# A change to a kernel

A Trainium2 kernel in Tile. Each change is traced through the code before it is run; then its result is given, and at the end why.

## The inputs

From the reference program:

~~~python
D_MODEL = 1024
BATCH = 1
SEQ = 1024
DEPTH = 2
DEC_BATCH = 8
DEC_SEQ = 8
PAST_LEN = 4096
PAGE_SIZE = 128
HEAD_DIM = 64
N_HEADS = 8
N_KV_HEADS = 2
KV_WIDTH = N_KV_HEADS * HEAD_DIM
WINDOW = 128
ATTN_BLOCK = 128
ROPE_THETA = 500000.0
ROPE_DIMS = HEAD_DIM // 4
ATTN_WIDTH = N_HEADS * HEAD_DIM
GMLP_WIDTH = D_MODEL - ATTN_WIDTH
GMLP_GROUPS = 4
GMLP_GW = GMLP_WIDTH // GMLP_GROUPS
CHUNK = 128
MIX_WIDTH = ATTN_WIDTH + GMLP_WIDTH
IN_WIDTH = ATTN_WIDTH + 2 * KV_WIDTH + 2 * GMLP_WIDTH
IN_SPLITS = (ATTN_WIDTH, ATTN_WIDTH + KV_WIDTH, ATTN_WIDTH + 2 * KV_WIDTH,
             ATTN_WIDTH + 2 * KV_WIDTH + GMLP_WIDTH)
D_FF = 2816
CONV_W = 3
EPS = 1e-6
NEG = -1e30
kernel_name = 'hymba_swa_sink_gmlp_convffn_adaln_step'
_drawn_inputs = setup_inputs
def setup_inputs(seed: int = 0) -> dict:
    key = jax.random.key(seed)
    ks = jax.random.split(key, 32)
    f32 = jnp.float32
    nrm = lambda k, shape, s: jax.random.normal(k, shape, f32) * s
    return {
        'x_prompt': nrm(ks[0], (BATCH, SEQ, D_MODEL), 1.0),
        'x_sample': nrm(ks[1], (DEC_BATCH, DEC_SEQ, D_MODEL), 1.0),
        'cache_k': nrm(ks[2], (DEPTH, DEC_BATCH, WINDOW, N_KV_HEADS, HEAD_DIM), 1.0),
        'cache_v': nrm(ks[3], (DEPTH, DEC_BATCH, WINDOW, N_KV_HEADS, HEAD_DIM), 1.0),
        'cache_conv': nrm(ks[4], (DEPTH, DEC_BATCH, CONV_W - 1, 2 * D_FF), 1.0),
        'c_prompt': nrm(ks[5], (BATCH, D_MODEL), 1.0),
        'c_sample': nrm(ks[6], (DEC_BATCH, D_MODEL), 1.0),
        'w_ada': nrm(ks[7], (DEPTH, D_MODEL, 6 * D_MODEL), 0.5 * D_MODEL ** -0.5),
        'b_ada': nrm(ks[8], (DEPTH, 6 * D_MODEL), 0.02),
        'g_attn': 1.0 + nrm(ks[9], (DEPTH, D_MODEL), 0.02),
        'w_in': nrm(ks[10], (DEPTH, D_MODEL, IN_WIDTH), D_MODEL ** -0.5),
        'g_q': 1.0 + nrm(ks[11], (DEPTH, HEAD_DIM), 0.02),
        'g_k': 1.0 + nrm(ks[12], (DEPTH, HEAD_DIM), 0.02),
        'sinks': nrm(ks[13], (DEPTH, N_HEADS), 1.0),
        'ln_g': 1.0 + nrm(ks[14], (DEPTH, GMLP_GROUPS, GMLP_GW), 0.02),
        'ln_b': nrm(ks[15], (DEPTH, GMLP_GROUPS, GMLP_GW), 0.02),
        'w_s': nrm(ks[16], (DEPTH, GMLP_GROUPS, CHUNK, CHUNK), CHUNK ** -0.5),
        'b_s': 1.0 + nrm(ks[17], (DEPTH, GMLP_GROUPS, CHUNK), 0.1),
        'w_out': nrm(ks[18], (DEPTH, MIX_WIDTH, D_MODEL), MIX_WIDTH ** -0.5),
        'g_ffn': 1.0 + nrm(ks[19], (DEPTH, D_MODEL), 0.02),
        'w_ffn_in': nrm(ks[20], (DEPTH, D_MODEL, 2 * D_FF), D_MODEL ** -0.5),
        'conv_w': nrm(ks[21], (DEPTH, CONV_W, 2 * D_FF), CONV_W ** -0.5),
        'conv_b': nrm(ks[22], (DEPTH, 2 * D_FF), 0.02),
        'w_ffn_out': nrm(ks[23], (DEPTH, D_FF, D_MODEL), D_FF ** -0.5),
    }
def setup_inputs(seed=0):
    import zlib
    import numpy as np
    out = dict(_drawn_inputs(seed))
    spreads = {}
    factors = {'g_q': 8.0,
     'g_k': 8.427,
     'sinks': 64.0,
     'ln_g': 8.213,
     'ln_b': 8.169,
     'g_ffn': 2.93,
     'conv_b': 7.014}
    for name, (base, spread) in spreads.items():
        noise = np.random.default_rng([zlib.crc32(name.encode()), seed]).standard_normal(out[name].shape)
        drawn = base * np.exp(spread * noise) if base else spread * noise
        out[name] = __import__('jax').numpy.asarray(drawn.astype(out[name].dtype))
    for name, factor in factors.items():
        out[name] = (out[name] * factor).astype(out[name].dtype)
    return out
~~~

## The kernel

This version passes the check below. Parts that the changes do not touch are left out, as marked.

~~~python
from contextlib import ExitStack
import concourse.bass as bass
import concourse.tile as tile
from concourse import mybir
from concourse._compat import with_exitstack
F32 = mybir.dt.float32
F32R = mybir.dt.float32r
I32 = mybir.dt.int32
AF = mybir.ActivationFunctionType
ALU = mybir.AluOpType
AX = mybir.AxisListType
PSUM = bass.MemoryType.PSUM
DRAM = bass.MemoryType.DRAM
P = 128
D = 1024
KD = D // P
NP = 1024
NSEQ = 8
DT = 8
NS = NSEQ * DT
T = NP + NS
DEPTH = 2
HD = 64
DFF = 2816
NF = DFF // P
NCH = 2 * NF
EPS = 1e-6
NEG = -1e30
MAGIC = float(0x5F3759DF)
THIRDS = ((0, 384), (384, 384), (768, 320))
NT = 9
U_ZV, U_ZU, U_QKV, U_O, U_FI, U_FO = 0, 4, 8, 14, 22, 66
NUNIT = 88
C_ID, C_ONE, C_CUR, C_MCUR, C_MPRV, C_BLK, C_COS, C_SIN = 0, 128, 256, 384, 512, 640, 704, 848
NCST = 992
L_BADA, L_GA, L_GF, L_CW, L_CB, L_GQ, L_GK, L_SINK, L_SINKS = 0, 48, 56, 64, 196, 240, 304, 368, 376
NLC = 380
@with_exitstack
def hybrid_decoder_kernel(
    ctx: ExitStack,
    tc: tile.TileContext,
    x_t, w, w_ada, c_t, cst, lc, ws, ln, bs, cache_k, cache_v, smask, halo,
    y, o_kp, o_vp, o_cp, o_ks, o_vs, o_g, o_cs,
):
    nc = tc.nc
    cp = ctx.enter_context(tc.tile_pool(name="cp", bufs=1))
    wp = ctx.enter_context(tc.tile_pool(name="wp", bufs=1))
    hp = ctx.enter_context(tc.tile_pool(name="hp", bufs=1))
    bp = ctx.enter_context(tc.tile_pool(name="bp", bufs=1))
    sp = ctx.enter_context(tc.tile_pool(name="sp", bufs=2))
    ps = ctx.enter_context(tc.tile_pool(name="ps", bufs=4, space=PSUM))
    dp = ctx.enter_context(tc.tile_pool(name="dp", bufs=1, space=DRAM))
    NB = 18
    def big(shape, dt, nm):
        return bp.tile(shape, dt, tag="b", name=nm, bufs=NB)
    def bank(tag, nm):
        return ps.tile([P, 512], F32, tag=tag, name=nm, bufs=4)
    def after(inst, prev):
        tc.add_manual_dep(
            inst.ins, prev.ins.name,
            mybir.DependencyInfo(mybir.DependencyClass.NoSync, mybir.DependencyReason.DATA),
            reason="issue order")
    cs = cp.tile([P, NCST], F32, name="cs")
    ident = cs[:, C_ID:C_ID + P]
    ones = cs[:, C_ONE:C_ONE + P]
# ... lines 66 to 69 left out
    cact = cp.tile([P, KD, 32], F32, name="cact")
# ... lines 71 to 74 left out
    mods = {}
    def load_lc(l):
        lcs[l] = cp.tile([P, NLC], F32, tag="lc", name=f"lc{l}", bufs=2)
        nc.sync.dma_start(out=lcs[l], in_=lc[l])
        mods[l] = cp.tile([P, 48, 9], F32, tag="mod", name=f"mod{l}", bufs=2)
    def ada(l, q, use_big=False):
        pm = bank("at", f"ada{l}{q}")
        for k in range(KD):
            if use_big:
                raw = big([P, 1024], F32, f"rb{l}{q}{k}")
            else:
                raw = wp.tile([P, 1024], F32, tag="raw", name=f"ra{l}{q}{k}", bufs=2)
            nc.sync.dma_start(out=raw, in_=w_ada[l, q, k])
            for j in range(4):
                nc.tensor.matmul(pm[32 * j:32 * j + 32, :256], lhsT=cact[:, k, :],
                                 rhs=raw[:, 256 * j:256 * j + 256],
                                 start=(k == 0), stop=(k == KD - 1))
        sb = sp.tile([P, 256], F32, tag="adasb", name=f"adasb{l}{q}", bufs=1)
        nc.vector.tensor_copy(sb, pm[:, :256])
        pt = bank("at", f"adat{l}{q}")
        for i in range(2):
            nc.tensor.transpose(pt[:, i * P:(i + 1) * P], sb[:, i * P:(i + 1) * P], ident)
        out = mods[l][:, 8 * q:8 * q + 8, :].rearrange("p (j i) t -> p i j t", i=2)
        src = pt[:, :256].rearrange("p (i j t) -> p i j t", i=2, j=4)[:, :, :, :9]
        b = lcs[l][:, L_BADA + 8 * q:L_BADA + 8 * q + 8].rearrange("p (j i) -> p i j", i=2)
        for i in range(2):
            nc.vector.tensor_tensor(out=out[:, i], in0=src[:, i],
                                    in1=b[:, i].unsqueeze(2).to_broadcast([P, 4, 9]), op=ALU.add)
    def unit(l, u):
        raw = wp.tile([P, 1024], F32, tag="raw", name=f"r{l}_{u}", bufs=2)
        nc.sync.dma_start(out=raw, in_=w[l, u])
        wh = wp.tile([P, 1024], F32R, tag="wh", name=f"wh{l}_{u}", bufs=6)
        wl = wp.tile([P, 1024], F32R, tag="wl", name=f"wl{l}_{u}", bufs=6)
        nc.scalar.activation(out=wh, in_=raw, func=AF.Copy)
        nc.vector.tensor_tensor(out=wl, in0=raw, in1=wh.bitcast(F32), op=ALU.subtract)
        return wh, wl
    def rsq(out, x, n, nm):
        y0 = sp.tile([P, n], F32, tag=f"ry{n}", name=f"ry{nm}", bufs=1)
        t0 = sp.tile([P, n], F32, tag=f"rt{n}", name=f"rt{nm}", bufs=1)
        nc.vector.tensor_scalar(out=y0.bitcast(I32), in0=x.bitcast(I32), scalar1=1, scalar2=None,
                                op0=ALU.logical_shift_right)
        nc.vector.tensor_scalar(out=y0.bitcast(I32), in0=y0.bitcast(I32), scalar1=-1.0, scalar2=MAGIC,
                                op0=ALU.mult, op1=ALU.add)
        for i in range(3):
            nc.vector.tensor_tensor(out=t0, in0=y0, in1=y0, op=ALU.mult)
            nc.vector.scalar_tensor_tensor(out=t0, in0=t0, scalar=-0.5, in1=x, op0=ALU.mult, op1=ALU.mult)
            nc.vector.scalar_tensor_tensor(out=out if i == 2 else y0, in0=t0, scalar=1.5, in1=y0,
                                           op0=ALU.add, op1=ALU.mult)
    def split(h, lo, x):
        nc.scalar.activation(out=h, in_=x, func=AF.Copy)
        nc.vector.tensor_tensor(out=lo, in0=x, in1=h.bitcast(F32), op=ALU.subtract)
    def h_tiles(t, nm):
        n = THIRDS[t][1]
        tag = "2" if t == 2 else ""
        bufs = 1 if t == 2 else 2
        hh = hp.tile([P, KD, n], F32R, tag="hh" + tag, name=f"hh{nm}{t}", bufs=bufs)
        hl = hp.tile([P, KD, n], F32R, tag="hl" + tag, name=f"hl{nm}{t}", bufs=bufs)
        return hh, hl
    def square_add(acc, xm, t, m, nm):
        o, n = THIRDS[t]
        if m == 0:
            nc.scalar.activation(out=acc[:, o:o + n], in_=xm[:, o:o + n], func=AF.Square)
        else:
            sq = sp.tile([P, 384], F32, tag="nsq", name=f"nsq{nm}{t}{m}", bufs=2)
            nc.scalar.activation(out=sq[:, :n], in_=xm[:, o:o + n], func=AF.Square)
            nc.vector.tensor_tensor(out=acc[:, o:o + n], in0=acc[:, o:o + n], in1=sq[:, :n], op=ALU.add)
    def norm(l, t, xs, acc, goff, qsh, qsc, nm):
        o, n = THIRDS[t]
        A = norm_scale(l, goff, qsc, nm) if t == 0 else norm_a[0]
        norm_a[0] = A
        sh = mods[l][:, 8 * qsh:8 * qsh + 8, :]
        pt = bank("at", f"nrm{nm}{t}")
        nj = (n + P - 1) // P
        ms = sp.tile([P, 3], F32, tag="ms", name=f"ms{nm}{t}")
        rr = sp.tile([P, 3], F32, tag="rr", name=f"rr{nm}{t}")
        for j in range(nj):
            m = min(P, n - j * P)
            nc.tensor.matmul(pt[:m, j:j + 1], lhsT=acc[:, o + j * P:o + j * P + m], rhs=ones[:, :1],
                             start=True, stop=True)
        if n < nj * P:
            nc.vector.memset(ms, 1.0)
            nc.vector.tensor_scalar(out=ms[:, :nj - 1], in0=pt[:, :nj - 1], scalar1=1.0 / D, scalar2=EPS,
                                    op0=ALU.mult, op1=ALU.add)
            m = n - (nj - 1) * P
            nc.vector.tensor_scalar(out=ms[:m, nj - 1:nj], in0=pt[:m, nj - 1:nj], scalar1=1.0 / D,
                                    scalar2=EPS, op0=ALU.mult, op1=ALU.add)
        else:
            nc.vector.tensor_scalar(out=ms, in0=pt[:, :nj], scalar1=1.0 / D, scalar2=EPS,
                                    op0=ALU.mult, op1=ALU.add)
        rsq(rr, ms, 3, f"n{nm}{t}")
        rb = bank("at", f"nrb{nm}{t}")
        for j in range(nj):
            m = min(P, n - j * P)
            dg = sp.tile([P, P], F32, tag="dg", name=f"dg{nm}{t}{j}", bufs=2)
            nc.vector.tensor_scalar(out=dg, in0=ident, scalar1=rr[:, j:j + 1], scalar2=None, op0=ALU.mult)
            nc.tensor.matmul(rb[:, j * P:j * P + m], lhsT=ones, rhs=dg[:, :m], start=True, stop=True)
        hh, hl = h_tiles(t, nm)
        np_ = min(n, NP - o)
        for k in range(KD):
            hf = big([P, 384], F32, f"hf{nm}{t}{k}")
            nc.vector.tensor_tensor(out=hf[:, :n], in0=xs[k][:, o:o + n], in1=rb[:, :n], op=ALU.mult)
            nc.vector.tensor_scalar(out=hf[:, :np_], in0=hf[:, :np_], scalar1=A[:, k, :1],
                                    scalar2=sh[:, k, :1], op0=ALU.mult, op1=ALU.add)
            if np_ < n:
                v = hf[:, np_:n].rearrange("p (s i) -> p s i", i=DT)
                nc.vector.tensor_tensor(out=v, in0=v, in1=A[:, k, 1:].unsqueeze(2).to_broadcast([P, NSEQ, DT]),
                                        op=ALU.mult)
                nc.vector.tensor_tensor(out=v, in0=v, in1=sh[:, k, 1:].unsqueeze(2).to_broadcast([P, NSEQ, DT]),
                                        op=ALU.add)
            split(hh[:, k, :], hl[:, k, :], hf[:, :n])
        return hh, hl
    norm_a = [None]
    def norm_scale(l, goff, qsc, nm):
        A = sp.tile([P, KD, 9], F32, tag="A", name=f"A{nm}", bufs=2)
        nc.vector.scalar_tensor_tensor(
            out=A, in0=mods[l][:, 8 * qsc:8 * qsc + 8, :], scalar=1.0,
            in1=lcs[l][:, goff:goff + 8].unsqueeze(2).to_broadcast([P, KD, 9]), op0=ALU.add, op1=ALU.mult)
        return A
    def residual(l, t, xm, pt, q, m, nm):
        o, n = THIRDS[t]
        g = mods[l][:, 8 * q + m, :]
        np_ = min(n, NP - o)
        nc.vector.scalar_tensor_tensor(out=xm[:, o:o + np_], in0=pt[:, :np_], scalar=g[:, :1],
                                       in1=xm[:, o:o + np_], op0=ALU.mult, op1=ALU.add)
        if np_ < n:
            tmp = sp.tile([P, NSEQ, DT], F32, tag="res", name=f"res{nm}{m}")
            nc.vector.tensor_tensor(out=tmp, in0=pt[:, np_:n].rearrange("p (s i) -> p s i", i=DT),
                                    in1=g[:, 1:].unsqueeze(2).to_broadcast([P, NSEQ, DT]), op=ALU.mult)
            xv = xm[:, NP:].rearrange("p (s i) -> p s i", i=DT)
            nc.vector.tensor_tensor(out=xv, in0=xv, in1=tmp, op=ALU.add)
    def mm3(pt, lh, ll, rh, rl, first, last):
        nc.tensor.matmul(pt, lhsT=lh, rhs=rh, start=first, stop=False)
        nc.tensor.matmul(pt, lhsT=lh, rhs=rl, start=False, stop=False)
        nc.tensor.matmul(pt, lhsT=ll, rhs=rh, start=False, stop=last)
    def chunk3(pts, wh, wl, k, rh, rl, first, last, thirds=(0, 1, 2)):
        for lhsT, r, f, e in ((wh, rh, first, False), (wh, rl, False, False), (wl, rh, False, last)):
            for t in thirds:
                n = THIRDS[t][1]
                nc.tensor.matmul(pts[t][:, :n], lhsT=lhsT, rhs=r[t][:, k, :], start=f, stop=e)
    tags = ["mm", "at"]
    load_lc(0)
    xs = []
    for m in range(KD):
        xm = big([P, T], F32, f"x0_{m}")
        nc.sync.dma_start(out=xm, in_=x_t[m])
        xs.append(xm)
    ada(0, 1, True)
    ada(0, 0, True)
    acc = big([P, T], F32, "acc0")
    for t in range(3):
        for m in range(KD):
            square_add(acc, xs[m], t, m, "i")
    for l in range(DEPTH):
        L = lcs[l]
        if l + 1 < DEPTH:
            load_lc(l + 1)
        if l > 0:
            xd = dp.tile([KD, P, T], F32, tag="xd", name=f"xd{l}")
            for m in range(KD):
                nc.sync.dma_start(out=xd[m], in_=xs[m])
            x_src = xd
        else:
            x_src = x_t
        h = [norm(l, t, xs, acc, L_GA, 0, 1, f"a{l}") for t in range(3)]
        HH = [a for a, _ in h]
        HL = [b for _, b in h]
        def htile(j):
            t = min(j // 3, 2)
            o = (960 if j == 8 else j * P) - THIRDS[t][0]
            return t, o
# ... lines 245 to 252 left out
        nc.sync.dma_start(out=lnt, in_=ln[l])
        bst = big([P, 4, P + NS], F32, f"bs{l}")
        nc.sync.dma_start(out=bst, in_=bs[l])
        zb = [big([P, T], F32, f"zb{l}_{g}") for g in range(4)]
        uz = [unit(l, U_ZV + i) for i in range(4)]
        for j in range(NT):
            t, o = htile(j)
            pt = bank("mm", f"zv{l}_{j}")
            for k in range(KD):
                wh = uz[k // 2][0].rearrange("p (k n) -> p k n", k=2)[:, k % 2]
# ... lines 263 to 266 left out
            st = sp.tile([P, 4, 6], F32, tag="bst", name=f"bst{l}_{j}")
            mv = sp.tile([P, 4, 2], F32, tag="bmv", name=f"bmv{l}_{j}")
# ... lines 269 to 271 left out
            vr = sp.tile([P, 4], F32, tag="vr", name=f"vr{l}_{j}")
            rs = sp.tile([P, 4], F32, tag="rs", name=f"rs{l}_{j}")
# ... lines 274 to 288 left out
                                        in1=bst[:, g, :P] if j < 8 else bst[:, g, P:], op=ALU.add)
            if j == 8:
                nc.sync.dma_start(out=o_g[l], in_=gf[64:])
        for g in range(4):
            wh, wl = unit(l, U_ZU + g)
            pts = [bank(tags[g % 2], f"zu{l}_{g}{t}") for t in range(3)]
            for k in range(KD):
                chunk3(pts, wh[:, k * P:(k + 1) * P], wl[:, k * P:(k + 1) * P], k, HH, HL, k == 0, k == KD - 1)
            gu = big([P, T], F32, f"gu{l}_{g}")
            for t, (o, n) in enumerate(THIRDS):
                nc.scalar.activation(out=gu[:, o:o + n], in_=pts[t][:, :n], func=AF.Gelu_apprx_tanh)
                nc.vector.tensor_tensor(out=zb[g][:, o:o + n], in0=zb[g][:, o:o + n], in1=gu[:, o:o + n],
                                        op=ALU.mult)
        if l == 0:
            for q in (2, 3, 4, 5):
                ada(0, q)
        uq = [unit(l, U_QKV + i) for i in range(6)]
        mixs = [None] * 3
        kpair = {}
        kpt = [None]
        va = big([P, 8, P], F32, f"va{l}")
        vt = {j: va[:, j] for j in range(8)}
        ablk = {}
        gqk = (L[:, L_GQ:L_GQ + HD], L[:, L_GK:L_GK + HD])
        def new_pair(b):
            if b % 2 == 0:
                kpt[0] = big([P, 2, 2, 256], F32R, f"kp{l}_{b}")
            kpair[b] = (kpt[0][:, b % 2, 0], kpt[0][:, b % 2, 1])
        new_pair(0)
        for a in kpair[0]:
            nc.vector.memset(a[:, :P].bitcast(F32), 0.0)
        def mix_attn(t):
            o, n = THIRDS[t]
            hh, hl = mixs[t]
            for j in range(3 * t, min(3 * t + 3, NT)):
                a = ablk[j]
                oo = j * P - o
                m = P if j < 8 else NS
                split(hh[:, 0:4, oo:oo + m], hl[:, 0:4, oo:oo + m], a[:, :, :m])
        def mix_gmlp(t):
            o, n = THIRDS[t]
            hh, hl = mixs[t]
            for g in range(4):
                split(hh[:, 4 + g, :], hl[:, 4 + g, :], zb[g][:, o:o + n])
        last = None
        for j in range(NT):
            t, o = htile(j)
            pq = bank("mm", f"q{l}_{j}")
            pk = bank("mm", f"k{l}_{j}")
            for k in range(KD):
# ... lines 339 to 350 left out
            ss = sp.tile([P, 10], F32, tag="ss", name=f"ss{l}_{j}")
            nc.vector.tensor_reduce(out=ss, in_=sq, axis=AX.X, op=ALU.add)
            nc.vector.tensor_scalar(out=ss, in0=ss, scalar1=1.0 / HD, scalar2=EPS, op0=ALU.mult, op1=ALU.add)
            qr = sp.tile([P, 10], F32, tag="qr", name=f"qr{l}_{j}")
# ... lines 355 to 358 left out
                nc.vector.tensor_tensor(out=v, in0=src[:, :(b - a) * HD].rearrange("p (h d) -> p h d", d=HD),
                                        in1=qr[:, a:b].unsqueeze(2).to_broadcast([P, b - a, HD]), op=ALU.mult)
                nc.vector.tensor_tensor(out=v, in0=v, in1=gg.unsqueeze(1).to_broadcast([P, b - a, HD]), op=ALU.mult)
            ta = sp.tile([P, 10, 16], F32, tag="ta", name=f"ta{l}_{j}", bufs=1)
            tb = sp.tile([P, 10, 16], F32, tag="tb", name=f"tb{l}_{j}", bufs=1)
            nc.vector.tensor_tensor(out=ta, in0=qk[:, :, :16],
                                    in1=cos_t[:, j].unsqueeze(1).to_broadcast([P, 10, 16]), op=ALU.mult)
            nc.vector.tensor_tensor(out=tb, in0=qk[:, :, :16],
                                    in1=sin_t[:, j].unsqueeze(1).to_broadcast([P, 10, 16]), op=ALU.mult)
            nc.vector.tensor_tensor(out=qk[:, :, 0:8], in0=ta[:, :, 0:8], in1=tb[:, :, 8:16], op=ALU.subtract)
            nc.vector.tensor_tensor(out=qk[:, :, 8:16], in0=ta[:, :, 8:16], in1=tb[:, :, 0:8], op=ALU.add)
            if j == 8:
                smp = big([P, 512], F32, f"smp{l}")
                vt[j] = smp[:, :P]
            v = vt[j]
            nc.scalar.activation(out=v, in_=pk[:, P:256], func=AF.Copy)
            if j == 7:
                nc.sync.dma_start(out=o_kp[l], in_=qk[:, 8:10])
                nc.sync.dma_start(out=o_vp[l], in_=v)
            if j == 8:
                nc.sync.dma_start(out=o_ks[l], in_=qk[64:, 8:10])
                nc.sync.dma_start(out=o_vs[l], in_=v[64:])
            qf = qk.rearrange("p h d -> p (h d)")
            pkt = bank("at", f"kt{l}_{j}")
            nc.tensor.transpose(pkt[:, :P], qf[:, 512:640], ident)
            pqt = bank("at", f"qt{l}_{j}")
            for c in range(4):
                nc.tensor.transpose(pqt[:, c * P:(c + 1) * P], qf[:, c * P:(c + 1) * P], ident)
            if j < 8:
# ... lines 388 to 414 left out
                mx = sp.tile([P, 8], F32, tag="mx", name=f"mx{l}_{j}")
                nc.vector.tensor_reduce(out=mx, in_=comb, axis=AX.X, op=ALU.max)
                sink = L[:, L_SINK:L_SINK + 8]
                rows, nr, width = comb, 8, P
            else:
                kts = smp[:, P:2 * P]
                nc.scalar.activation(out=kts, in_=pkt[:, :P], func=AF.Copy)
                qsv = smp[:, 2 * P:]
                qts = qsv.rearrange("p (s c i) -> p s c i", s=8, c=4)
                nc.vector.tensor_copy(
                    qts, pqt.rearrange("p (c t) -> p c t", c=4)[:, :, 64:].rearrange("p c (s i) -> p s c i", i=DT))
                sm = big([P, 2, 256], F32, f"sm{l}")
                after(nc.sync.dma_start(out=sm, in_=smask), last)
                ck = big([P, NSEQ, P], F32, f"ck{l}")
                after(nc.sync.dma_start(out=ck, in_=cache_k[l]), last)
                cv_ = big([P, NSEQ, P], F32, f"cv{l}")
                after(nc.sync.dma_start(out=cv_, in_=cache_v[l]), last)
                comb = big([P, 4, 256], F32, f"cb{l}_{j}")
                for g in range(2):
                    r = slice(64 * g, 64 * g + 64)
# ... lines 435 to 445 left out
                mx = sp.tile([P, 4], F32, tag="mx4", name=f"mx{l}_{j}")
# ... lines 447 to 449 left out
            ng = sp.tile([P, nr], F32, tag=f"ng{nr}", name=f"ng{l}_{j}")
            nc.vector.scalar_tensor_tensor(out=ng, in0=mx, scalar=HD ** -0.5, in1=sink, op0=ALU.mult, op1=ALU.max)
            es = sp.tile([P, nr], F32, tag=f"es{nr}", name=f"es{l}_{j}")
# ... lines 453 to 455 left out
            sums = sp.tile([P, nr], F32, tag=f"sums{nr}", name=f"sums{l}_{j}")
# ... lines 457 to 460 left out
            nc.vector.reciprocal(out=sums, in_=sums)
            nc.vector.tensor_tensor(out=rows, in0=rows, in1=sums.unsqueeze(2).to_broadcast([P, nr, width]),
                                    op=ALU.mult)
            if j % 2 == 0:
                abt = big([P, 2, 4, P], F32, f"ab{l}_{j}")
            ab = abt[:, j % 2]
            ablk[j] = ab
            pav = bank("at", f"av{l}_{j}")
            if j < 8:
                for g in range(2):
# ... lines 471 to 481 left out
                    nc.tensor.matmul(pav[r, :], lhsT=vt[j][:, r], rhs=pc[:, 0], start=True, stop=(j == 0))
                    if j > 0:
                        nc.tensor.matmul(pav[r, :], lhsT=vt[j - 1][:, r], rhs=pc[:, 1], start=False, stop=True)
                last = nc.scalar.activation(out=ab, in_=pav.rearrange("p (c q) -> p c q", c=4), func=AF.Copy)
            else:
                for hf in range(2):
                    ptr = bank("at", f"pts{l}_{hf}")
# ... lines 489 to 494 left out
                    for g in range(2):
                        r = slice(64 * g, 64 * g + 64)
                        nc.tensor.matmul(pav[r, P * hf:P * hf + P], lhsT=vt[j][:, r], rhs=pc[:, 2 * g + 1],
                                         start=True, stop=False)
                        for s in range(4):
                            nc.tensor.matmul(pav[r, P * hf + 32 * s:P * hf + 32 * s + 32],
                                             lhsT=cv_[:, 4 * hf + s, r], rhs=pc[:, 2 * g, 32 * s:32 * s + 32],
                                             start=False, stop=(s == 3))
                av = pav[:, :256].rearrange("p (s c i) -> p c s i", c=4, i=DT)
                for c in range(4):
                    last = nc.scalar.activation(out=ab[:, c, :NS].rearrange("p (s i) -> p s i", i=DT), in_=av[:, c],
                                                func=AF.Copy)
            if j % 3 == 2:
                t3 = j // 3
                mixs[t3] = h_tiles(t3, f"m{l}")
                mix_attn(t3)
                mix_gmlp(t3)
        MH = [a for a, _ in mixs]
        ML = [b for _, b in mixs]
        xs = []
        acc = None
        units = []
        def out_m(m, thirds, wh, wl):
            pts = {t: bank(tags[(m + (t if len(thirds) == 1 else 0)) % 2], f"o{l}_{m}{t}") for t in thirds}
            for k in range(KD):
                chunk3(pts, wh[:, k * P:(k + 1) * P], wl[:, k * P:(k + 1) * P], k, MH, ML, k == 0, k == KD - 1,
                       thirds)
            for t in thirds:
                residual(l, t, xs[m], pts[t], 2, m, f"o{l}")
                square_add(acc, xs[m], t, m, f"o{l}")
        acc = big([P, T], F32, f"acco{l}")
        for m in range(KD):
            xm = big([P, T], F32, f"x{l}m{m}")
            after(nc.sync.dma_start(out=xm, in_=x_src[m]), last)
            xs.append(xm)
# ... lines 530 to 534 left out
        for t in range(3):
            for m in range(4, 8):
                out_m(m, (t,), *units[m - 4])
            h.append(norm(l, t, xs, acc, L_GF, 3, 4, f"f{l}"))
        HH = [a for a, _ in h]
        HL = [b for _, b in h]
        hb = big([P, NCH * 18], F32, f"hal{l}")
# ... lines 542 to 545 left out
        prods = {}
        def ffn_in(f):
            res = []
            for i in range(2):
                wh, wl = unit(l, U_FI + 2 * f + i)
                ch = i * NF + f
                pts = [bank(tags[i], f"f{l}_{f}{i}{t}") for t in range(3)]
                for k in range(KD):
                    chunk3(pts, wh[:, k * P:(k + 1) * P], wl[:, k * P:(k + 1) * P], k, HH, HL, k == 0, k == KD - 1)
                raw = big([P, NP], F32, f"hu{l}_{f}{i}")
                rs = sp.tile([P, NSEQ, 2 + DT], F32, tag="hus", name=f"hus{l}_{f}{i}", bufs=2)
                nc.gpsimd.tensor_copy(rs[:, :, :2], hal[i][:, f])
                for t, (o, n) in enumerate(THIRDS):
                    np_ = min(n, NP - o)
                    nc.scalar.activation(out=raw[:, o:o + np_], in_=pts[t][:, :np_], func=AF.Copy)
                    if np_ < n:
                        nc.scalar.activation(out=rs[:, :, 2:], in_=pts[t][:, np_:n].rearrange("p (s i) -> p s i", i=DT),
                                             func=AF.Copy)
                nc.gpsimd.tensor_copy(ncp[:, ch], raw[:, NP - 2:])
                nc.gpsimd.tensor_copy(hal[i][:, f], rs[:, :, DT:])
                a = big([P, T], F32, f"cv{l}_{f}{i}")
                w0, w1, w2 = (L[:, L_CW + j * NCH + ch:L_CW + j * NCH + ch + 1] for j in range(3))
                cb = L[:, L_CB + ch:L_CB + ch + 1]
                asv = a[:, NP:].rearrange("p (s i) -> p s i", i=DT)
                nc.scalar.activation(out=a[:, :NP], in_=raw, func=AF.Identity, scale=w2, bias=cb)
                nc.scalar.activation(out=asv, in_=rs[:, :, 2:], func=AF.Identity, scale=w2, bias=cb)
                for sh, wt in ((1, w1), (2, w0)):
                    nc.vector.scalar_tensor_tensor(out=a[:, sh:NP], in0=raw[:, :NP - sh], scalar=wt,
                                                   in1=a[:, sh:NP], op0=ALU.mult, op1=ALU.add)
                    nc.vector.scalar_tensor_tensor(out=asv, in0=rs[:, :, 2 - sh:2 - sh + DT], scalar=wt, in1=asv,
                                                   op0=ALU.mult, op1=ALU.add)
                if i == 0:
                    nc.scalar.activation(out=a, in_=a, func=AF.Silu)
                res.append(a)
            nc.vector.tensor_tensor(out=res[1], in0=res[0], in1=res[1], op=ALU.mult)
            prods[f] = res[1]
        def ffn_split(f):
            ph = big([P, 1, T], F32R, f"ph{l}_{f}")
            pl = big([P, 1, T], F32R, f"pl{l}_{f}")
            split(ph[:, 0], pl[:, 0], prods[f])
            prods[f] = (ph, pl)
        def ffn_out_m(m, fs, us, thirds):
            pts = {t: bank(tags[(m + (t if len(thirds) == 1 else 0)) % 2], f"y{l}_{fs[0]}{m}{t}") for t in thirds}
            for i, f in enumerate(fs):
                ph, pl = prods[f]
                rh = [ph[:, :, o:o + n] for o, n in THIRDS]
                rl = [pl[:, :, o:o + n] for o, n in THIRDS]
                wh, wl = us[i]
                chunk3(pts, wh[:, m * P:(m + 1) * P], wl[:, m * P:(m + 1) * P], 0, rh, rl, i == 0, i == len(fs) - 1,
                       thirds)
            for t in thirds:
                residual(l, t, xs[m], pts[t], 5, m, f"y{l}{fs[0]}")
        def ffn_out(fs):
            for f in fs:
                ffn_split(f)
            us = [unit(l, U_FO + f) for f in fs]
            for m in range(KD):
                ffn_out_m(m, fs, us, (0, 1, 2))
        for f in range(NF):
            ffn_in(f)
            if f % 2 == 0 and 2 <= f < NF - 1:
                ffn_out((f - 2, f - 1))
            if l + 1 < DEPTH and f >= 4 and f % 2 == 1 and f < 16:
                ada(l + 1, (f - 5) // 2)
        ffn_out((NF - 2,))
        ffn_split(NF - 1)
        us = [unit(l, U_FO + NF - 1)]
        if l + 1 < DEPTH:
            acc = big([P, T], F32, f"accn{l}")
        for t, (o, n) in enumerate(THIRDS):
            for m in range(KD):
                ffn_out_m(m, (NF - 1,), us, (t,))
                if l + 1 < DEPTH:
                    square_add(acc, xs[m], t, m, f"n{l}")
                else:
                    nc.sync.dma_start(out=y[m, :, o:o + n], in_=xs[m][:, o:o + n])
        nc.sync.dma_start(out=o_cp[l], in_=ncp)
        for i in range(2):
            nc.sync.dma_start(out=o_cs[l, i], in_=hal[i])
def _consts(np):
    c = np.zeros((P, NCST), np.float32)
# ... lines 627 to 635 left out
    pos = np.concatenate([np.arange(1024), 4096 + np.tile(np.arange(DT), NSEQ)]).astype(np.float32)
# ... lines 637 to 645 left out
    for hf in range(2):
# ... lines 647 to 651 left out
_OUTS = [
# ... lines 653 to 656 left out
def kernel(**inputs):
# ... lines 658 to 662 left out
    cst, smask = _consts(np)
    def feat(v):
        v = v.reshape(v.shape[:-1] + (v.shape[-1] // P, P))
        return np.moveaxis(v, -1, 0)
    x = np.concatenate([a["x_prompt"].reshape(NP, D), a["x_sample"].reshape(NS, D)], axis=0)
    x_t = x.T.reshape(KD, P, T)
# ... lines 669 to 695 left out
    w_ada = a["w_ada"].reshape(DEPTH, KD, P, 6, 1024).transpose(0, 3, 1, 2, 4)
# ... lines 697 to 710 left out
    ws[..., P:] = np.tile(a["w_s"][:, :, :DT, :DT].transpose(0, 3, 1, 2), (1, P // DT, 1, NSEQ))
    ln = np.stack([a["ln_g"].reshape(DEPTH, 512), a["ln_b"].reshape(DEPTH, 512)], axis=1)
    ln = np.broadcast_to(ln[:, None], (DEPTH, P, 2, 512))
    bs = np.concatenate([a["b_s"], np.tile(a["b_s"][:, :, :DT], (1, 1, NSEQ))], axis=2)
    bs = np.broadcast_to(bs[:, None], (DEPTH, P, 4, P + NS))
    ck = a["cache_k"].reshape(DEPTH, NSEQ, P, P).transpose(0, 3, 1, 2)
    cv = a["cache_v"].reshape(DEPTH, NSEQ, P, P).transpose(0, 2, 1, 3)
# ... lines 718 to 722 left out
    for name, v in ins:
        v = np.ascontiguousarray(v)
        arrays[f"in_{name}"] = v
        args.append(nc.dram_tensor(f"in_{name}", v.shape, mybir.dt.from_np(v.dtype), kind="ExternalInput").ap())
    for name, shape in _OUTS:
        args.append(nc.dram_tensor(f"out_{name}", shape, F32, kind="ExternalOutput").ap())
# ... lines 729 to 745 left out
~~~

## The check

Each version is built for the chip and then run in the instruction-level simulator with its race detector on. The run must end, and the outputs must be finite and agree with the reference within bounds. A version can fail by a data race, a semaphore race, a deadlock, NaN or inf, wrong values, a read of memory that it has not written, or a refusal by the build. The simulator fills memory that was never written with NaN and refuses most reads of bytes that still belong to an earlier tile. Tile gives a tile its slot at its first write; tiles of one tag take their slots in the order in which the code first writes them, while other ready work may be reordered; a deadlock over slots is found when the kernel is built. The race detector takes semaphore waits and drains, with what follows from them, as order. Queue order serves between TensorE's matmuls and transposes, except in the row-tile case below; on another engine it does not order a compute instruction's write after an earlier compute instruction's read, whatever the distance. It also counts as data races, when nothing orders them, two engines on one PSUM bank and 32-partition quadrant, reads included; two matmuls from different row tiles of one tiling mode into one bank and quadrant; and two Pool instructions in which different Q7 cores both read or both write the same 16 partitions, the cores being counted from each operand's start partition. A wait on an engine's compute instruction covers its earlier compute instructions. Most reads of SBUF or PSUM bytes last written under another tensor's name are refused, padding included.

## Change 1, to the kernel above

~~~diff
--- before.py
+++ after.py
@@ -51,8 +51,11 @@
     ps = ctx.enter_context(tc.tile_pool(name="ps", bufs=4, space=PSUM))
     dp = ctx.enter_context(tc.tile_pool(name="dp", bufs=1, space=DRAM))
     NB = 18
+    NRAW = 2
     def big(shape, dt, nm):
         return bp.tile(shape, dt, tag="b", name=nm, bufs=NB)
+    def third(nm):
+        return sp.tile([P, 384], F32, tag="n3", name=nm, bufs=5)
     def bank(tag, nm):
         return ps.tile([P, 512], F32, tag=tag, name=nm, bufs=4)
     def after(inst, prev):
@@ -77,19 +80,25 @@
         lcs[l] = cp.tile([P, NLC], F32, tag="lc", name=f"lc{l}", bufs=2)
         nc.sync.dma_start(out=lcs[l], in_=lc[l])
         mods[l] = cp.tile([P, 48, 9], F32, tag="mod", name=f"mod{l}", bufs=2)
-    def ada(l, q, use_big=False):
-        pm = bank("at", f"ada{l}{q}")
-        for k in range(KD):
-            if use_big:
-                raw = big([P, 1024], F32, f"rb{l}{q}{k}")
-            else:
-                raw = wp.tile([P, 1024], F32, tag="raw", name=f"ra{l}{q}{k}", bufs=2)
-            nc.sync.dma_start(out=raw, in_=w_ada[l, q, k])
-            for j in range(4):
-                nc.tensor.matmul(pm[32 * j:32 * j + 32, :256], lhsT=cact[:, k, :],
-                                 rhs=raw[:, 256 * j:256 * j + 256],
-                                 start=(k == 0), stop=(k == KD - 1))
-        sb = sp.tile([P, 256], F32, tag="adasb", name=f"adasb{l}{q}", bufs=1)
+    ada_ps = {}
+    def ada_load(l, q, k, use_big=False):
+        if use_big:
+            raw = big([P, 1024], F32, f"rb{l}{q}{k}")
+        else:
+            raw = wp.tile([P, 1024], F32, tag=("wh", "wl")[k % 2], name=f"ra{l}{q}{k}", bufs=6)
+        nc.sync.dma_start(out=raw, in_=w_ada[l, q, k])
+        return raw
+    def ada_mm(l, q, k, raw):
+        if k == 0:
+            ada_ps[l, q] = bank("at", f"ada{l}{q}")
+        pm = ada_ps[l, q]
+        for j in range(4):
+            nc.tensor.matmul(pm[32 * j:32 * j + 32, :256], lhsT=cact[:, k, :],
+                             rhs=raw[:, 256 * j:256 * j + 256],
+                             start=(k == 0), stop=(k == KD - 1))
+        if k < KD - 1:
+            return
+        sb = third(f"adasb{l}{q}")[:, :256]
         nc.vector.tensor_copy(sb, pm[:, :256])
         pt = bank("at", f"adat{l}{q}")
         for i in range(2):
@@ -100,8 +109,15 @@
         for i in range(2):
             nc.vector.tensor_tensor(out=out[:, i], in0=src[:, i],
                                     in1=b[:, i].unsqueeze(2).to_broadcast([P, 4, 9]), op=ALU.add)
+    def ada(l, n):
+        for _ in range(n):
+            if ada_next[l] < 48:
+                q, k = divmod(ada_next[l], KD)
+                ada_next[l] += 1
+                ada_mm(l, q, k, ada_load(l, q, k))
+    ada_next = [16, 0]
     def unit(l, u):
-        raw = wp.tile([P, 1024], F32, tag="raw", name=f"r{l}_{u}", bufs=2)
+        raw = wp.tile([P, 1024], F32, tag="raw", name=f"r{l}_{u}", bufs=NRAW)
         nc.sync.dma_start(out=raw, in_=w[l, u])
         wh = wp.tile([P, 1024], F32R, tag="wh", name=f"wh{l}_{u}", bufs=6)
         wl = wp.tile([P, 1024], F32R, tag="wl", name=f"wl{l}_{u}", bufs=6)
@@ -130,27 +146,27 @@
         hh = hp.tile([P, KD, n], F32R, tag="hh" + tag, name=f"hh{nm}{t}", bufs=bufs)
         hl = hp.tile([P, KD, n], F32R, tag="hl" + tag, name=f"hl{nm}{t}", bufs=bufs)
         return hh, hl
-    def square_add(acc, xm, t, m, nm):
+    def square_sum(acc, xm, t, m, nm):
         o, n = THIRDS[t]
         if m == 0:
-            nc.scalar.activation(out=acc[:, o:o + n], in_=xm[:, o:o + n], func=AF.Square)
+            if "a" not in acc:
+                acc["a"] = big([P, T], F32, f"acc{nm}")
+            acc[t] = acc["a"][:, o:o + n]
+            nc.scalar.activation(out=acc[t][:, :n], in_=xm[:, o:o + n], func=AF.Square)
         else:
-            sq = sp.tile([P, 384], F32, tag="nsq", name=f"nsq{nm}{t}{m}", bufs=2)
+            sq = third(f"nsq{nm}{t}{m}")
             nc.scalar.activation(out=sq[:, :n], in_=xm[:, o:o + n], func=AF.Square)
-            nc.vector.tensor_tensor(out=acc[:, o:o + n], in0=acc[:, o:o + n], in1=sq[:, :n], op=ALU.add)
-    def norm(l, t, xs, acc, goff, qsh, qsc, nm):
+            nc.gpsimd.tensor_tensor(out=acc[t][:, :n], in0=acc[t][:, :n], in1=sq[:, :n], op=ALU.add)
+    def norm_r(acc, t, nm):
         o, n = THIRDS[t]
-        A = norm_scale(l, goff, qsc, nm) if t == 0 else norm_a[0]
-        norm_a[0] = A
-        sh = mods[l][:, 8 * qsh:8 * qsh + 8, :]
+        nj = (n + P - 1) // P
         pt = bank("at", f"nrm{nm}{t}")
-        nj = (n + P - 1) // P
+        for j in range(nj):
+            m = min(P, n - j * P)
+            nc.tensor.matmul(pt[:m, j:j + 1], lhsT=acc[t][:, j * P:j * P + m], rhs=ones[:, :1],
+                             start=True, stop=True)
         ms = sp.tile([P, 3], F32, tag="ms", name=f"ms{nm}{t}")
         rr = sp.tile([P, 3], F32, tag="rr", name=f"rr{nm}{t}")
-        for j in range(nj):
-            m = min(P, n - j * P)
-            nc.tensor.matmul(pt[:m, j:j + 1], lhsT=acc[:, o + j * P:o + j * P + m], rhs=ones[:, :1],
-                             start=True, stop=True)
         if n < nj * P:
             nc.vector.memset(ms, 1.0)
             nc.vector.tensor_scalar(out=ms[:, :nj - 1], in0=pt[:, :nj - 1], scalar1=1.0 / D, scalar2=EPS,
@@ -163,16 +179,25 @@
                                     op0=ALU.mult, op1=ALU.add)
         rsq(rr, ms, 3, f"n{nm}{t}")
         rb = bank("at", f"nrb{nm}{t}")
+        dgs = third(f"dg{nm}{t}")
         for j in range(nj):
             m = min(P, n - j * P)
-            dg = sp.tile([P, P], F32, tag="dg", name=f"dg{nm}{t}{j}", bufs=2)
+            dg = dgs[:, j * P:(j + 1) * P]
             nc.vector.tensor_scalar(out=dg, in0=ident, scalar1=rr[:, j:j + 1], scalar2=None, op0=ALU.mult)
             nc.tensor.matmul(rb[:, j * P:j * P + m], lhsT=ones, rhs=dg[:, :m], start=True, stop=True)
+        return rb
+    def norm_x(k, t, xm, rb, nm, own):
+        o, n = THIRDS[t]
+        hf = xm[:, o:o + n] if own else third(f"hf{nm}{t}{k}")[:, :n]
+        nc.vector.tensor_tensor(out=hf, in0=xm[:, o:o + n], in1=rb[:, :n], op=ALU.mult)
+        return hf
+    def norm_h(l, t, hfs, A, qsh, nm):
+        o, n = THIRDS[t]
+        sh = mods[l][:, 8 * qsh:8 * qsh + 8, :]
         hh, hl = h_tiles(t, nm)
         np_ = min(n, NP - o)
         for k in range(KD):
-            hf = big([P, 384], F32, f"hf{nm}{t}{k}")
-            nc.vector.tensor_tensor(out=hf[:, :n], in0=xs[k][:, o:o + n], in1=rb[:, :n], op=ALU.mult)
+            hf = hfs[k]()
             nc.vector.tensor_scalar(out=hf[:, :np_], in0=hf[:, :np_], scalar1=A[:, k, :1],
                                     scalar2=sh[:, k, :1], op0=ALU.mult, op1=ALU.add)
             if np_ < n:
@@ -181,9 +206,11 @@
                                         op=ALU.mult)
                 nc.vector.tensor_tensor(out=v, in0=v, in1=sh[:, k, 1:].unsqueeze(2).to_broadcast([P, NSEQ, DT]),
                                         op=ALU.add)
-            split(hh[:, k, :], hl[:, k, :], hf[:, :n])
+            split(hh[:, k, :], hl[:, k, :], hf)
         return hh, hl
-    norm_a = [None]
+    def norm(l, t, xs, acc, A, qsh, nm):
+        rb = norm_r(acc, t, nm)
+        return norm_h(l, t, [lambda k=k: norm_x(k, t, xs[k], rb, nm, False) for k in range(KD)], A, qsh, nm)
     def norm_scale(l, goff, qsc, nm):
         A = sp.tile([P, KD, 9], F32, tag="A", name=f"A{nm}", bufs=2)
         nc.vector.scalar_tensor_tensor(
@@ -213,29 +240,39 @@
                 nc.tensor.matmul(pts[t][:, :n], lhsT=lhsT, rhs=r[t][:, k, :], start=f, stop=e)
     tags = ["mm", "at"]
     load_lc(0)
-    xs = []
-    for m in range(KD):
-        xm = big([P, T], F32, f"x0_{m}")
-        nc.sync.dma_start(out=xm, in_=x_t[m])
-        xs.append(xm)
-    ada(0, 1, True)
-    ada(0, 0, True)
-    acc = big([P, T], F32, "acc0")
+    xs = [big([P, T], F32, f"x0_{m}") for m in range(KD)]
+    def load_x(t):
+        o, n = THIRDS[t]
+        for m in range(KD):
+            nc.sync.dma_start(out=xs[m][:, o:o + n], in_=x_t[m, :, o:o + n])
+    acc0 = {}
+    def first_x(t):
+        acc = acc0
+        for m in range(KD):
+            square_sum(acc, xs[m], t, m, "i")
+        rb = norm_r(acc, t, "i")
+        for m in range(KD):
+            norm_x(m, t, xs[m], rb, "i", True)
+    load_x(0)
+    first_x(0)
+    uz = [unit(0, U_ZV + i) for i in range(4)]
+    for q in (1, 0):
+        for k in range(KD):
+            ada_mm(0, q, k, ada_load(0, q, k, True))
+    load_x(1)
+    load_x(2)
+    A1 = norm_scale(0, L_GA, 1, "a0")
+    h = []
     for t in range(3):
-        for m in range(KD):
-            square_add(acc, xs[m], t, m, "i")
+        if t > 0:
+            first_x(t)
+        o, n = THIRDS[t]
+        h.append(norm_h(0, t, [lambda k=k: xs[k][:, o:o + n] for k in range(KD)], A1, 0, "a0"))
     for l in range(DEPTH):
         L = lcs[l]
         if l + 1 < DEPTH:
             load_lc(l + 1)
-        if l > 0:
-            xd = dp.tile([KD, P, T], F32, tag="xd", name=f"xd{l}")
-            for m in range(KD):
-                nc.sync.dma_start(out=xd[m], in_=xs[m])
-            x_src = xd
-        else:
-            x_src = x_t
-        h = [norm(l, t, xs, acc, L_GA, 0, 1, f"a{l}") for t in range(3)]
+        x_src = x_t if l == 0 else xd
         HH = [a for a, _ in h]
         HL = [b for _, b in h]
         def htile(j):
@@ -254,7 +291,6 @@
         bst = big([P, 4, P + NS], F32, f"bs{l}")
         nc.sync.dma_start(out=bst, in_=bs[l])
         zb = [big([P, T], F32, f"zb{l}_{g}") for g in range(4)]
-        uz = [unit(l, U_ZV + i) for i in range(4)]
         for j in range(NT):
             t, o = htile(j)
             pt = bank("mm", f"zv{l}_{j}")
@@ -289,6 +325,8 @@
                                         in1=bst[:, g, :P] if j < 8 else bst[:, g, P:], op=ALU.add)
             if j == 8:
                 nc.sync.dma_start(out=o_g[l], in_=gf[64:])
+            elif l == 0:
+                ada(0, 2)
         for g in range(4):
             wh, wl = unit(l, U_ZU + g)
             pts = [bank(tags[g % 2], f"zu{l}_{g}{t}") for t in range(3)]
@@ -299,9 +337,8 @@
                 nc.scalar.activation(out=gu[:, o:o + n], in_=pts[t][:, :n], func=AF.Gelu_apprx_tanh)
                 nc.vector.tensor_tensor(out=zb[g][:, o:o + n], in0=zb[g][:, o:o + n], in1=gu[:, o:o + n],
                                         op=ALU.mult)
-        if l == 0:
-            for q in (2, 3, 4, 5):
-                ada(0, q)
+            if l == 0:
+                ada(0, 2)
         uq = [unit(l, U_QKV + i) for i in range(6)]
         mixs = [None] * 3
         kpair = {}
@@ -330,8 +367,9 @@
             hh, hl = mixs[t]
             for g in range(4):
                 split(hh[:, 4 + g, :], hl[:, 4 + g, :], zb[g][:, o:o + n])
-        last = None
-        for j in range(NT):
+        qks, pks, sfm = {}, {}, {}
+        abt, smp, cvt, lasts = [None], [None], [None], [None]
+        def attn_in(j):
             t, o = htile(j)
             pq = bank("mm", f"q{l}_{j}")
             pk = bank("mm", f"k{l}_{j}")
@@ -359,8 +397,8 @@
                 nc.vector.tensor_tensor(out=v, in0=src[:, :(b - a) * HD].rearrange("p (h d) -> p h d", d=HD),
                                         in1=qr[:, a:b].unsqueeze(2).to_broadcast([P, b - a, HD]), op=ALU.mult)
                 nc.vector.tensor_tensor(out=v, in0=v, in1=gg.unsqueeze(1).to_broadcast([P, b - a, HD]), op=ALU.mult)
-            ta = sp.tile([P, 10, 16], F32, tag="ta", name=f"ta{l}_{j}", bufs=1)
-            tb = sp.tile([P, 10, 16], F32, tag="tb", name=f"tb{l}_{j}", bufs=1)
+            tt = third(f"tt{l}_{j}")[:, :320].rearrange("p (a h d) -> p a h d", a=2, d=16)
+            ta, tb = tt[:, 0], tt[:, 1]
             nc.vector.tensor_tensor(out=ta, in0=qk[:, :, :16],
                                     in1=cos_t[:, j].unsqueeze(1).to_broadcast([P, 10, 16]), op=ALU.mult)
             nc.vector.tensor_tensor(out=tb, in0=qk[:, :, :16],
@@ -368,8 +406,8 @@
             nc.vector.tensor_tensor(out=qk[:, :, 0:8], in0=ta[:, :, 0:8], in1=tb[:, :, 8:16], op=ALU.subtract)
             nc.vector.tensor_tensor(out=qk[:, :, 8:16], in0=ta[:, :, 8:16], in1=tb[:, :, 0:8], op=ALU.add)
             if j == 8:
-                smp = big([P, 512], F32, f"smp{l}")
-                vt[j] = smp[:, :P]
+                smp[0] = big([P, 512], F32, f"smp{l}")
+                vt[j] = smp[0][:, :P]
             v = vt[j]
             nc.scalar.activation(out=v, in_=pk[:, P:256], func=AF.Copy)
             if j == 7:
@@ -378,6 +416,9 @@
             if j == 8:
                 nc.sync.dma_start(out=o_ks[l], in_=qk[64:, 8:10])
                 nc.sync.dma_start(out=o_vs[l], in_=v[64:])
+            qks[j] = qk
+        def attn_scores(j):
+            qk = qks.pop(j)
             qf = qk.rearrange("p h d -> p (h d)")
             pkt = bank("at", f"kt{l}_{j}")
             nc.tensor.transpose(pkt[:, :P], qf[:, 512:640], ident)
@@ -417,18 +458,18 @@
                 sink = L[:, L_SINK:L_SINK + 8]
                 rows, nr, width = comb, 8, P
             else:
-                kts = smp[:, P:2 * P]
+                kts = smp[0][:, P:2 * P]
                 nc.scalar.activation(out=kts, in_=pkt[:, :P], func=AF.Copy)
-                qsv = smp[:, 2 * P:]
+                qsv = smp[0][:, 2 * P:]
                 qts = qsv.rearrange("p (s c i) -> p s c i", s=8, c=4)
                 nc.vector.tensor_copy(
                     qts, pqt.rearrange("p (c t) -> p c t", c=4)[:, :, 64:].rearrange("p c (s i) -> p s c i", i=DT))
                 sm = big([P, 2, 256], F32, f"sm{l}")
-                after(nc.sync.dma_start(out=sm, in_=smask), last)
+                after(nc.sync.dma_start(out=sm, in_=smask), lasts[0])
                 ck = big([P, NSEQ, P], F32, f"ck{l}")
-                after(nc.sync.dma_start(out=ck, in_=cache_k[l]), last)
-                cv_ = big([P, NSEQ, P], F32, f"cv{l}")
-                after(nc.sync.dma_start(out=cv_, in_=cache_v[l]), last)
+                after(nc.sync.dma_start(out=ck, in_=cache_k[l]), lasts[0])
+                cv_ = cvt[0] = big([P, NSEQ, P], F32, f"cv{l}")
+                after(nc.sync.dma_start(out=cv_, in_=cache_v[l]), lasts[0])
                 comb = big([P, 4, 256], F32, f"cb{l}_{j}")
                 for g in range(2):
                     r = slice(64 * g, 64 * g + 64)
@@ -461,9 +502,12 @@
             nc.vector.reciprocal(out=sums, in_=sums)
             nc.vector.tensor_tensor(out=rows, in0=rows, in1=sums.unsqueeze(2).to_broadcast([P, nr, width]),
                                     op=ALU.mult)
+            sfm[j] = comb
+        def attn_out(j):
+            comb = sfm.pop(j)
             if j % 2 == 0:
-                abt = big([P, 2, 4, P], F32, f"ab{l}_{j}")
-            ab = abt[:, j % 2]
+                abt[0] = big([P, 2, 4, P], F32, f"ab{l}_{j}")
+            ab = abt[0][:, j % 2]
             ablk[j] = ab
             pav = bank("at", f"av{l}_{j}")
             if j < 8:
@@ -482,7 +526,7 @@
                     nc.tensor.matmul(pav[r, :], lhsT=vt[j][:, r], rhs=pc[:, 0], start=True, stop=(j == 0))
                     if j > 0:
                         nc.tensor.matmul(pav[r, :], lhsT=vt[j - 1][:, r], rhs=pc[:, 1], start=False, stop=True)
-                last = nc.scalar.activation(out=ab, in_=pav.rearrange("p (c q) -> p c q", c=4), func=AF.Copy)
+                lasts[0] = nc.scalar.activation(out=ab, in_=pav.rearrange("p (c q) -> p c q", c=4), func=AF.Copy)
             else:
                 for hf in range(2):
                     ptr = bank("at", f"pts{l}_{hf}")
@@ -498,17 +542,27 @@
                                          start=True, stop=False)
                         for s in range(4):
                             nc.tensor.matmul(pav[r, P * hf + 32 * s:P * hf + 32 * s + 32],
-                                             lhsT=cv_[:, 4 * hf + s, r], rhs=pc[:, 2 * g, 32 * s:32 * s + 32],
+                                             lhsT=cvt[0][:, 4 * hf + s, r], rhs=pc[:, 2 * g, 32 * s:32 * s + 32],
                                              start=False, stop=(s == 3))
                 av = pav[:, :256].rearrange("p (s c i) -> p c s i", c=4, i=DT)
                 for c in range(4):
-                    last = nc.scalar.activation(out=ab[:, c, :NS].rearrange("p (s i) -> p s i", i=DT), in_=av[:, c],
+                    lasts[0] = nc.scalar.activation(out=ab[:, c, :NS].rearrange("p (s i) -> p s i", i=DT), in_=av[:, c],
                                                 func=AF.Copy)
             if j % 3 == 2:
                 t3 = j // 3
                 mixs[t3] = h_tiles(t3, f"m{l}")
                 mix_attn(t3)
                 mix_gmlp(t3)
+        attn_in(0)
+        attn_in(1)
+        attn_scores(0)
+        for j in range(NT):
+            if j + 2 < NT:
+                attn_in(j + 2)
+            if j + 1 < NT:
+                attn_scores(j + 1)
+            attn_out(j)
+        last = lasts[0]
         MH = [a for a, _ in mixs]
         ML = [b for _, b in mixs]
         xs = []
@@ -521,8 +575,9 @@
                        thirds)
             for t in thirds:
                 residual(l, t, xs[m], pts[t], 2, m, f"o{l}")
-                square_add(acc, xs[m], t, m, f"o{l}")
-        acc = big([P, T], F32, f"acco{l}")
+                square_sum(acc, xs[m], t, m, f"o{l}")
+        acc = {}
+        A2 = norm_scale(l, L_GF, 4, f"f{l}")
         for m in range(KD):
             xm = big([P, T], F32, f"x{l}m{m}")
             after(nc.sync.dma_start(out=xm, in_=x_src[m]), last)
@@ -535,7 +590,7 @@
         for t in range(3):
             for m in range(4, 8):
                 out_m(m, (t,), *units[m - 4])
-            h.append(norm(l, t, xs, acc, L_GF, 3, 4, f"f{l}"))
+            h.append(norm(l, t, xs, acc, A2, 3, f"f{l}"))
         HH = [a for a, _ in h]
         HL = [b for _, b in h]
         hb = big([P, NCH * 18], F32, f"hal{l}")
@@ -578,11 +633,11 @@
                     nc.scalar.activation(out=a, in_=a, func=AF.Silu)
                 res.append(a)
             nc.vector.tensor_tensor(out=res[1], in0=res[0], in1=res[1], op=ALU.mult)
-            prods[f] = res[1]
-        def ffn_split(f):
+            split_prod(f, res[1])
+        def split_prod(f, prod):
             ph = big([P, 1, T], F32R, f"ph{l}_{f}")
             pl = big([P, 1, T], F32R, f"pl{l}_{f}")
-            split(ph[:, 0], pl[:, 0], prods[f])
+            split(ph[:, 0], pl[:, 0], prod)
             prods[f] = (ph, pl)
         def ffn_out_m(m, fs, us, thirds):
             pts = {t: bank(tags[(m + (t if len(thirds) == 1 else 0)) % 2], f"y{l}_{fs[0]}{m}{t}") for t in thirds}
@@ -596,29 +651,36 @@
             for t in thirds:
                 residual(l, t, xs[m], pts[t], 5, m, f"y{l}{fs[0]}")
         def ffn_out(fs):
-            for f in fs:
-                ffn_split(f)
             us = [unit(l, U_FO + f) for f in fs]
             for m in range(KD):
                 ffn_out_m(m, fs, us, (0, 1, 2))
         for f in range(NF):
             ffn_in(f)
-            if f % 2 == 0 and 2 <= f < NF - 1:
+            if l == 0:
+                ada(0, 4)
+            if f % 2 == 0 and 2 <= f < NF - 2:
                 ffn_out((f - 2, f - 1))
-            if l + 1 < DEPTH and f >= 4 and f % 2 == 1 and f < 16:
-                ada(l + 1, (f - 5) // 2)
-        ffn_out((NF - 2,))
-        ffn_split(NF - 1)
-        us = [unit(l, U_FO + NF - 1)]
+            if l == 0 and f >= 2:
+                ada(1, 2 if f < 8 else 3)
+        ffn_out((NF - 4, NF - 3))
+        fs = (NF - 2, NF - 1)
+        us = [unit(l, U_FO + f) for f in fs]
         if l + 1 < DEPTH:
-            acc = big([P, T], F32, f"accn{l}")
+            uz = [unit(l + 1, U_ZV + i) for i in range(4)]
+            xd = dp.tile([KD, P, T], F32, tag="xd", name="xd")
+            A1 = norm_scale(l + 1, L_GA, 1, f"a{l + 1}")
+        h = []
+        acc = {}
         for t, (o, n) in enumerate(THIRDS):
             for m in range(KD):
-                ffn_out_m(m, (NF - 1,), us, (t,))
+                ffn_out_m(m, fs, us, (t,))
                 if l + 1 < DEPTH:
-                    square_add(acc, xs[m], t, m, f"n{l}")
+                    square_sum(acc, xs[m], t, m, f"n{l}")
+                    nc.sync.dma_start(out=xd[m, :, o:o + n], in_=xs[m][:, o:o + n])
                 else:
                     nc.sync.dma_start(out=y[m, :, o:o + n], in_=xs[m][:, o:o + n])
+            if l + 1 < DEPTH:
+                h.append(norm(l + 1, t, xs, acc, A1, 0, f"a{l + 1}"))
         nc.sync.dma_start(out=o_cp[l], in_=ncp)
         for i in range(2):
             nc.sync.dma_start(out=o_cs[l, i], in_=hal[i])
~~~

### Trace

1. The diff in order.
 - `third`: sp tag "n3", 5 × [P,384]. It replaces nsq, dg, adasb, ta and tb.
 - `ada` becomes `ada_load`/`ada_mm` plus a counter `ada_next`. Its raws move from tag "raw" to "wh"/"wl", and one "at" bank stays open across calls.
 - `square_sum` adds on Pool. acc becomes a dict over one big tile.
 - norm is split into norm_r, norm_x and norm_h; norm_a goes.
 - The start is loaded by thirds, with layer 0 normalised in place in xs.
 - uz is hoisted, xd is written by slices, and the layer 1 norms move into the end of layer 0.
 - Attention is split into three pipelined functions.
 - FFN splits its product at once; the last two f are grouped.

2. n3 space. Removed per partition: nsq 2·1536 = 3072, dg 2·512 = 1024, adasb 1024, ta and tb 2·640 = 1280, in all 6400 B. Added: 5·1536 = 7680, a growth of 1280 B.
 Printed totals: wp 8192 + 24576 + 24576 = 57344; hp 2·24576 + 2·10240 = 69632; bp 18·4352 = 78336; cp 3968 + 1024 + 3040 + 3456 = 11488. The sum is 216800.
 sp adds 7680 and small tags: A 576, res 512, hus 640, the statistics roughly 1500. That is about 227.7 KB now and about 226.4 KB before.
 The passing version already exceeds 208 KiB (212992), so the builder's limit here lies higher; 224 KiB is 229376, leaving at most about 1.7 KB. Left-out lines may hold more tiles, so the exact total cannot be formed. Nothing printed overruns.

3. Does each ada chunk land before its reader? For layer 0 the counter starts at 16 (q=2, k=0). In zv, j=0..7 takes 2 each, giving 32; zu has four g, giving 40. So q=2, 3 and 4 are finished before `A2 = norm_scale(l, L_GF, 4, ...)`, the shift of q=3 and the first residual with q=2. `ada(0, 4)` at f=0 and f=1 reaches 48, so q=5 is done before the first `ffn_out` at f=2.
 Layer 1: f=2..7 gives 12, then 3 per f; 48 is reached at f=19, before A1 of layer 1. Both q=1 and q=0 of layer 0 are issued before the first A1. In order.

4. The open "at" bank. Could pm plus others exceed four? zu with g odd takes 3 "at" banks, plus pm, making 4; the finishing `pt` comes after the gelus that release those three. ffn_in with i=1 and ffn_out with odd m are the same: 3 + 1. With 3 chunks per f, a q may end and the next begin: pm, pt, new pm, three at most. The counter is 40 after zu, a multiple of 8, so none is open in attention.
 The four j write quadrants 32j of one bank, all K=128, so they are column tiles of one row tile. Each start clears its own quadrant; the Trainium skill's PSUM page makes quadrants independent for `first_mm`.

5. wh/wl slots, 6 each. During zv uz holds 4 of each and ada takes one at a time from the other two. uq takes all six with no ada in attention. At the end of layer 0, us (2) + uz (4) is six, and ada finished at f=19. The next request is the zu unit of layer 1, after us is done. The ada tile is F32 and the unit tile F32R, both 4096 B, and each is written whole by its own DMA or split.

6. Layer 0 in place. xs[m] is first written by load_x(0) in columns 0..383; load_x(1) and (2) write 384..767 and 768..1087 before first_x(1) and (2). `norm_x(..., True)` overwrites xs with x·r after the squares have read it; both are tile accesses that Tile orders. norm_h then scales the same view. Is raw x needed later? The residual reloads from `x_src = x_t`, so no. The lambda using `o` and `n` is called inside norm_h in the same trip.

7. norm_r at t=2: n=320, nj=3, last m=64. The memset of ms covers partitions 64..127 of column 2, rr is full, and dg is written whole in `dgs[:, 256:384]`. rb is written 0..319 and read 0..319. `third` is 384 wide. Sound.

8. Pool add: `nc.gpsimd.tensor_tensor` takes acc and sq, both SBUF, fp32, start partition 0. Each Q7 core stays on its own 16 partitions. PSUM is not touched. The neighbouring Pool copies (rs, ncp, hal) are SBUF; their dependencies are tracked by tile.

9. n3 order: nsq, dgs, hf, adasb and tt. Each one's last reader is in code before or at the next few allocations; hf is made lazily by `hfs[k]()`, one at a time. At no point are more than five needed by later code. No cycle.

10. Pipelined attention and hh slots. `mixs[0]` at attn_out(2) takes HH[0]'s slot; attn_in issued so far runs to j=4, and HH[0] is read by j=0..2 only. At j=5 attn_in(7) is issued, and HH[1] serves j=3..5. At j=8 the readers j=6, 7, 8 of HH[2] are done. ablk[3t..3t+2] are set at each mix.

11. Pipelined big slots. At scores(8): zb 4, va 1, ab6 1, kp 1, comb_7 1, smp, sm, ck, cv_, cb 5, qk at most 1, about 14. Mid trip: zb 4, va 1, kp 2, ab 2, comb 2, qk 2, leaving five for temporaries. The tiles in lines 388 to 414 and 471 to 481 are left out, so this is not exact. The DMAs use `lasts[0]`, now the ACT copy of j=6, already issued; not a cycle. Names shared across functions go through qks, sfm, cvt, smp, abt; left-out lines could name a local, which is not guessed at.

12. FFN big slots at the tightest place. f=20 no longer calls ffn_out, so at ffn_in(21): xs 8, hb 1, ph/pl of 18, 19, 20 make 6, total 15. hu0, cv0, hu1 fill 18; cv1 takes hu0's slot once the tap instructions and Pool copy have read it. After the product cv0 and hu1 are free: res[1], ph, pl make 15 + 3 = 18. Exactly NB, and no release waits on later code. acc of the f norm is dead by then.
 At the tail: 8 + 1 + 4 + acc 1 = 14.

13. xd: each third is written from xs after its residual; 24 slices cover all columns, and layer 1's reads come after under one tile. norm with own False leaves xs raw, so xd holds x. hh for layer 1 takes slots of the FFN's h, last read in ffn_in(21). HH in attn_in is bound again only after the attention calls.

14. Weighing. No certain fault was met. The riskiest new access is ph/pl of f=21 at 18 of 18 slots; it closes on the product `in0=res[0], in1=res[1]`, which frees cv0. What remains open is SBUF room in step 2 and the left-out attention temporaries. The forecast is a pass, with the build's space or slots as the residual risk.

Verdict before the run: it passes the check (chance of passing: 75 in 100).

### Result

The version passed the check.

## Why change 1 passed

A near version deadlocked:

~~~text
DeadlockException: Deadlock detected!
Tile acco02_3454 (needed by I-3455, InstActivation from kernel.py::151) is waiting for a slot of tag 'acc' of pool 'sp' (bufs=2); all of that tag's slots are held by acco00_3445, acco01_3448.
Tile ra050_4565 (needed by I-4566, InstDMACopy from kernel.py::87) is waiting for a slot of tag 'wh' of pool 'wp' (bufs=6); all of that tag's slots are held by wh0_18_3746, wh0_19_3752, wh0_20_3758, wh0_21_3764, wh0_22_4367, wh0_23_4465.
Tile nsqo003_3730 (needed by I-3731, InstActivation from kernel.py::154) is waiting for a slot of tag 'nsq' of pool 'sp' (bufs=2); all of that tag's slots are held by nsqo021_3549, nsqo022_3645.
[cut]
~~~

From that version to this one (the hunks that bear on the fault; 5 others are left out):

~~~diff
--- before.py
+++ after.py
@@ -51,8 +51,10 @@
     ps = ctx.enter_context(tc.tile_pool(name="ps", bufs=4, space=PSUM))
     dp = ctx.enter_context(tc.tile_pool(name="dp", bufs=1, space=DRAM))
-    NB = 17
+    NB = 18
     NRAW = 2
     def big(shape, dt, nm):
         return bp.tile(shape, dt, tag="b", name=nm, bufs=NB)
+    def third(nm):
+        return sp.tile([P, 384], F32, tag="n3", name=nm, bufs=5)
     def bank(tag, nm):
         return ps.tile([P, 512], F32, tag=tag, name=nm, bufs=4)
@@ -148,8 +150,10 @@
         o, n = THIRDS[t]
         if m == 0:
-            acc[t] = sp.tile([P, 384], F32, tag="acc", name=f"acc{nm}{t}", bufs=2)
+            if "a" not in acc:
+                acc["a"] = big([P, T], F32, f"acc{nm}")
+            acc[t] = acc["a"][:, o:o + n]
             nc.scalar.activation(out=acc[t][:, :n], in_=xm[:, o:o + n], func=AF.Square)
         else:
-            sq = sp.tile([P, 384], F32, tag="nsq", name=f"nsq{nm}{t}{m}", bufs=2)
+            sq = third(f"nsq{nm}{t}{m}")
             nc.scalar.activation(out=sq[:, :n], in_=xm[:, o:o + n], func=AF.Square)
             nc.gpsimd.tensor_tensor(out=acc[t][:, :n], in0=acc[t][:, :n], in1=sq[:, :n], op=ALU.add)
~~~

The sum-of-squares buffer could most easily have broken. In the out-projection, m = 4 to 7 run one third at a time, and `norm` follows each third. The calls for m = 0 to 3 stand in left-out lines. The message's holders nsqo021 and nsqo022 (third 2, m = 1 and 2) show that all three thirds were open there before m = 4. So three accumulators are live before the first `norm` can free one.

The near version gave each third its own tile of `tag="acc"`, `bufs=2`. acco00 and acco01 held both slots and acco02 waited. The adds for third 2 then could not run, so nsqo021 and nsqo022 kept both nsq slots. nsqo003 (third 0, m = 3) waited behind them, so third 0 could not finish and release acco00. The wait for ra050, behind units 18 to 23, is likely downstream.

This version writes `acc["a"] = big([P, T], F32, f"acc{nm}")` once and takes `acc["a"][:, o:o + n]` for each third. One slot serves all three, so no third waits for another's release. `NB = 18` gives the big pool one slot more; whether 17 would do is not run. The squares also move from two nsq slots to the five of `third`, which loosens the other link of the cycle; neither change is run without the other. The kernel before the change also had one big accumulator. The deciding rule, that a tile waits until a slot of its tag is released, is what the message prints.

On a chip. No chip run of this version is shown, and a pass in the simulator leaves that open.

The trace in hindsight. The forecast was right. Step 1 notes "acc becomes a dict over one big tile", which is what removes the wait on tag `acc`, but no later step asks how many thirds are open at once in the out-projection. Step 9 closes the new `third` ring with "No cycle" and no count there, although nsq slots were part of the near version's cycle. Step 12's 18 of 18 for f = 21 recounts correctly (15 + 3), as do step 3's counter (16, 32, 40, 48) and step 10's slots.

Steps 2 and 11 rested partly on left-out lines; the pass settles both doubts, SBUF room and attention slots, for this build.

To carry over. When a shared accumulator is split into per-part tiles, or its tag changed, count how many parts are open before the first one's last reader. With fewer slots, the scratch tiles feeding the blocked part can hold their ring and close a cycle.
